# A hybrid layer: two FFNs, gMLP and SSM mixing, gated embedding

A Trainium2 kernel in Tile, and a series of changes to it. Each change is traced through the code, then its result is given.

Weights are cut into units: `load_units` fetches each into a `raw` slot (3), and `split` makes a `hi` (ACT) and a `lo` (DVE) tile from it, with five slots for each. `mm3` multiplies split operands in three TensorE passes into PSUM banks, which ACT and DVE evacuate. Transposes and other side work are put off with `defer` and traced by `tick()` when the modelled matmul time `pe_us` reaches them, or earlier by `need`. The stages are a first FFN, the `zv`, `za` and `zu` blocks, the SSM slices between gate products, the mixing output, a second FFN and a gated embedding. Slots, dependencies and semaphores are derived from the traced accesses; inside `tc.manual_schedule` the named engines keep traced order.

## The inputs

The reference program's inputs, by name, type and shape:

~~~text
x: float32 [1, 1024, 1024]
p: float32 [1, 1, 1024, 256]
ffn1_w_in: float32 [1, 1024, 5632]
ffn1_w_out: float32 [1, 2816, 1024]
ln1_g: float32 [1, 1024]
ln1_b: float32 [1, 1024]
mix_w_in: float32 [1, 1024, 3584]
ssm_lambda_re: float32 [1, 32, 64]
ssm_lambda_im: float32 [1, 32, 64]
ssm_log_dt: float32 [1, 32]
ssm_b_re: float32 [1, 32, 64, 16]
ssm_b_im: float32 [1, 32, 64, 16]
ssm_c_re: float32 [1, 32, 16, 64]
ssm_c_im: float32 [1, 32, 16, 64]
ssm_d: float32 [1, 512]
ssm_glu_w: float32 [1, 512, 512]
ssm_glu_b: float32 [1, 512]
gmlp_ln_g: float32 [1, 512]
gmlp_ln_b: float32 [1, 512]
gmlp_w_s: float32 [1, 8, 128, 128]
gmlp_b_s: float32 [1, 8, 128]
up_a: float32 [1, 512, 1024]
up_b: float32 [1, 512, 1024]
mix_w_out: float32 [1, 1024, 1024]
ln2_g: float32 [1, 1024]
ln2_b: float32 [1, 1024]
ffn2_w_in: float32 [1, 1024, 5632]
ffn2_w_out: float32 [1, 2816, 1024]
ln3_g: float32 [1, 1024]
ln3_b: float32 [1, 1024]
ple_w_proj: float32 [1, 256, 1024]
ple_w_gate: float32 [1, 1024, 1024]
~~~

## The kernel

This version passes the check below. Parts that the changes do not touch are left out, as marked.

~~~python
import math
from contextlib import ExitStack
import concourse.bass as bass
import concourse.tile as tile
from concourse import mybir
from concourse.masks import make_identity
from concourse._compat import with_exitstack
F32 = mybir.dt.float32
F32R = mybir.dt.float32r
I32 = mybir.dt.int32
AF = mybir.ActivationFunctionType
ALU = mybir.AluOpType
PSUM = bass.MemoryType.PSUM
DRAM = bass.MemoryType.DRAM
P = 128
T = 1024
D = 1024
NT = T // P
KD = D // P
FF = 2816
NF = FF // P
LGRP = 4
FGRP = 2
NG = 32
CH = 16
NS = 64
QS = 8
NCK = T // QS
DS = NG * CH
HEADS = 8
HD = 64
CHUNK = 128
EPS = 1e-5
ALPHA = 2.0 ** 0.25
WBUFS = 5
LN_US = 13.0
RAWBUFS = 3
AHEAD = 3
MAGIC = 12582912.0
@with_exitstack
def hybrid_layer(ctx, tc, t, out):
    nc = tc.nc
    DVE, ACT, POOL, PE = nc.vector, nc.scalar, nc.gpsimd, nc.tensor
    def pool(name, bufs=1, side="left", **kw):
        return tc.tile_pool(name=name, bufs=bufs, side=side, **kw)
    const = ctx.enter_context(pool("const"))
    wraw_p = ctx.enter_context(pool("wraw", RAWBUFS))
    wsp_p = ctx.enter_context(pool("wsp", WBUFS))
    ps = ctx.enter_context(tc.tile_pool(name="ps", bufs=6, space=PSUM))
    pst = ctx.enter_context(tc.tile_pool(name="pst", bufs=2, space=PSUM))
    dram = ctx.enter_context(tc.tile_pool(name="dram", bufs=1, space=DRAM))
    def bank(name):
        return ps.tile([P, 512], F32, name=name, tag="mm")
    def tbank(name):
        return pst.tile([P, 512], F32, name=name, tag="tr")
    def split(hi, lo, src):
        ACT.copy(out=hi, in_=src)
        DVE.tensor_sub(out=lo, in0=src, in1=hi.bitcast(F32))
    pe_us = [0.0]
    put_off = []
    def defer(us, key, fn):
        put_off.append((pe_us[0] + us, key, fn))
    def run_due(due):
        i = 0
        while i < len(put_off):
            if due(put_off[i]):
                put_off.pop(i)[2]()
                i = 0
            else:
                i += 1
    def tick():
        run_due(lambda e: e[0] <= pe_us[0])
    def need(*keys):
        run_due(lambda e: e[1] in keys)
    units, unit_at = [], {}
    made = {}
    def add_unit(key, pieces):
        unit_at[key] = len(units)
        units.append((key, pieces))
    def cols(w, c0, n):
        return w[:, c0:c0 + n].rearrange("(k p) c -> p k c", p=P)
    def ffn_units(nm, w_in, w_out):
        def io(f):
            add_unit((nm, "g", f), [(0, 1024, cols(w_in, f * P, P))])
            add_unit((nm, "u", f), [(0, 1024, cols(w_in, FF + f * P, P))])
        def oo(f):
            add_unit((nm, "o", f), [(0, 1024, w_out[f * P:(f + 1) * P, :])])
        for step in ffn_steps():
            if step[0] == "h":
                io(step[1])
            else:
                for f in step[1]:
                    oo(f)
# ... lines 94 to 111 left out
    ffn_units("f1", w1i, w1o)
    for nm, c0 in (("zv", 2 * DS), ("za", 0), ("zu", DS)):
        for q in range(4):
            add_unit((nm, q), [(0, 1024, wm[q * 256:(q + 1) * 256, c0:c0 + 512].rearrange("(k p) c -> p k c", p=P))])
    for m in range(KD):
        for nm, c0 in (("ga", 3 * DS), ("gb", 3 * DS + D)):
            add_unit((nm, m), [(0, 1024, cols(wm, c0 + m * P, P))])
    for q in range(2):
        add_unit(("gl", q), [(0, 1024, t["ssm_glu_w"][0][q * 256:(q + 1) * 256, :].rearrange("(k p) c -> p k c", p=P))])
    def up_steps():
        steps = []
        for m in range(KD):
            steps.append(("h", m))
            if m in (2, 4):
                steps.append(("o", [m - 2, m - 1]))
        steps.append(("o", list(range(4, KD))))
        return steps
    for step in up_steps():
        if step[0] == "h":
            m = step[1]
            add_unit(("up", m), [(0, 512, cols(upa, m * P, P)), (512, 512, cols(upb, m * P, P))])
        else:
            for m in step[1]:
                add_unit(("mo", m), [(0, 1024, wmo[m * P:(m + 1) * P, :])])
# ... lines 136 to 142 left out
    def load_units(upto):
        while len(loaded) <= min(upto, len(units) - 1):
            i = len(loaded)
            raw = wraw_p.tile([P, 1024], F32, name=f"wr{i}", tag="raw")
            for o, n, src in units[i][1]:
                dst = raw[:, o:o + n]
                if len(src.shape) == 3:
                    dst = dst.rearrange("p (k c) -> p k c", c=src.shape[2])
                nc.sync.dma_start(out=dst, in_=src)
            loaded.append(raw)
    n_split = [0]
    def make_units(upto):
        while n_split[0] <= min(upto, len(units) - 1):
            i = n_split[0]
            load_units(i)
            hi = wsp_p.tile([P, 1024], F32R, name=f"wh{i}", tag="hi")
            lo = wsp_p.tile([P, 1024], F32R, name=f"wl{i}", tag="lo")
            split(hi, lo, loaded[i])
            made[units[i][0]] = (hi, lo)
            n_split[0] += 1
            load_units(i + RAWBUFS)
    def unit(key, inner):
        i = unit_at[key]
        make_units(i + (0 if i < 4 else AHEAD))
        hi, lo = made.pop(key)
        v = lambda a: a.rearrange("p (k c) -> p k c", c=inner)
        return v(hi), v(lo)
    ident = const.tile([P, P], F32, name="ident")
    make_identity(nc, ident)
    def load_ln(p, g, b, n, nm):
        gt = p.tile([P, n], F32, name=f"lng_{nm}", tag="lng")
        bt = p.tile([P, n], F32, name=f"lnb_{nm}", tag="lnb")
        gbT = p.tile([P, 2, n // P], F32, name=f"lnT_{nm}", tag="lnT")
        for i, (w, v) in enumerate(((gt, g), (bt, b))):
            nc.gpsimd.dma_start(out=w, in_=v[0].partition_broadcast(P))
            nc.gpsimd.dma_start(out=gbT[:, i, :], in_=v[0].rearrange("(k p) -> p k", p=P), allow_slow_non_contiguous=True)
        return gt, bt, gbT
    small = ctx.enter_context(pool("small", 3))
    def normalize(y, n, nm):
        nst = n // 512
        st = small.tile([P, 2, 6], F32, name=f"st_{nm}", tag="st")
        for i in range(nst):
            DVE.bn_stats(out=st[:, i, :], in_=y[:, i * 512:(i + 1) * 512])
        mv = small.tile([P, 2], F32, name=f"mv_{nm}", tag="mv")
        DVE.bn_aggr(out=mv, in_=st[:, :nst, :].rearrange("p a b -> p (a b)"))
        r = small.tile([P, 4], F32, name=f"rs_{nm}", tag="rs")
        h, rv, w = r[:, 0:1], r[:, 1:2], r[:, 2:3]
        DVE.tensor_scalar(out=h, in0=mv[:, 1:2], scalar1=EPS, scalar2=0.5, op0=ALU.add, op1=ALU.mult)
        DVE.tensor_scalar(out=rv.bitcast(I32), in0=h.bitcast(I32), scalar1=-0.5,
                          scalar2=float(0x5F3759DF - (1 << 22) - (1 << 31)), op0=ALU.mult, op1=ALU.add)
        for _ in range(3):
            DVE.scalar_tensor_tensor(out=w, in0=rv, scalar=h, in1=rv, op0=ALU.mult, op1=ALU.mult)
            DVE.scalar_tensor_tensor(out=rv, in0=w, scalar=-1.5, in1=rv, op0=ALU.add, op1=ALU.mult)
        DVE.tensor_scalar(out=y, in0=y, scalar1=mv[:, 0:1], scalar2=rv, op0=ALU.subtract, op1=ALU.mult)
    def to_T(src, xh, xl, tt, nm, tmp=None, gbT=None):
        for q in range(2):
            tb = tbank(f"xt_{nm}_{tt}_{q}")
            for i in range(4):
                k = 4 * q + i
                PE.transpose(tb[:, i * P:(i + 1) * P], src[:, k * P:(k + 1) * P], ident)
            if gbT is not None:
                xf = tmp.tile([P, 512], F32, name=f"xf_{nm}_{tt}_{q}", tag="sg")
                for i in range(4):
                    k = 4 * q + i
                    ACT.activation(out=xf[:, i * P:(i + 1) * P], in_=tb[:, i * P:(i + 1) * P], func=AF.Identity,
                                   scale=gbT[:, 0, k:k + 1], bias=gbT[:, 1, k:k + 1])
                tb = xf
            split(xh[:, 4 * q:4 * q + 4, tt * P:(tt + 1) * P], xl[:, 4 * q:4 * q + 4, tt * P:(tt + 1) * P],
                  tb.rearrange("p (k c) -> p k c", c=P))
    def norm_tile(xa, tt, xh, xl, nm, tmp, gb):
        y = xa[:, tt, :]
        normalize(y, D, f"{nm}_{tt}")
        def rest():
            to_T(y, xh, xl, tt, nm, tmp, gb[2])
            POOL.tensor_tensor(out=y, in0=y, in1=gb[0], op=ALU.mult)
            POOL.tensor_tensor(out=y, in0=y, in1=gb[1], op=ALU.add)
            if nm == "x1":
                nc.gpsimd.dma_start(out=x1_d[tt], in_=y)
        defer(LN_US, ("x", tt), rest)
    def keep_busy(n):
        idle = bank("idle")
        for _ in range(n):
            PE.matmul(idle[:, 0:P], lhsT=ident, rhs=ident, start=True, stop=True)
    def mm3(acc, a, b, start, stop):
        (ah, al), (bh, bl) = a, b
        PE.matmul(acc, lhsT=ah, rhs=bh, start=start, stop=False)
        PE.matmul(acc, lhsT=ah, rhs=bl, start=False, stop=False)
        PE.matmul(acc, lhsT=al, rhs=bh, start=False, stop=stop)
        pe_us[0] += 3 * 0.216 * bh.shape[-1] / 512
    def three(acc, terms):
        n = len(terms)
        for i, (a, b) in enumerate(terms):
            tick()
            mm3(acc, a, b, i == 0, i == n - 1)
    def at(w, *ix):
        return w[0][ix], w[1][ix]
    def snake(accs, n, lhs, rhs, done):
        order = list(range(0, n, 2))
        if snaked[0]:
            order.reverse()
        snaked[0] = not snaked[0]
        for q in order:
            for i, acc in enumerate(accs):
                tick()
                for k in (q, q + 1):
                    mm3(acc, lhs(i, k), rhs(k), k == order[0], k == order[-1] + 1)
                if q == order[-1]:
                    done(i, acc)
    snaked = [False]
    def ffn(nm, xh, xl, xa, gp, tmp, after, hooks={}):
        g_t, w_t = {}, {}
        def hidden(f, halves):
            for f, h in halves:
                if h == 0:
                    w_t[f] = {}
                    g_t[f] = gp.tile([P, 2, T], F32R, name=f"g_{nm}_{f}", tag="g")
# ... lines 259 to 261 left out
                for acc, k in ((pg, "g"), (pu, "u")):
                    if h == 0:
                        w_t[f][k] = unit((nm, k, f), P)
                    w = w_t[f][k]
                    for i in range(2) if (nm, f, h) == ("f1", 0, 0) and acc is pg else (None,):
                        o = slice(512) if i is None else slice(256 * i, 256 * i + 256)
                        c = slice(512 * h + (o.start or 0), 512 * h + o.stop)
                        need(*[("x", j) for j in range(c.start // P, c.stop // P)])
                        three(acc[:, o], [(at(w, slice(None), k), (xh[:, k, c], xl[:, k, c])) for k in range(KD)])
                sg = tmp.tile([P, 512], F32, name=f"sg_{nm}_{f}_{h}", tag="sg")
                ACT.activation(out=sg, in_=pg, func=AF.Silu)
                gf = tmp.tile([P, 512], F32, name=f"gf_{nm}_{f}_{h}", tag="gf")
# ... lines 274 to 277 left out
        for si, step in enumerate(steps):
            if step[0] == "h":
                f = step[1]
                with tc.manual_schedule(engines={ACT.engine, DVE.engine}) if (nm, f) == ("f1", 0) else ExitStack():
                    hidden(f, ((0, 0), (1, 0), (0, 1), (1, 1)) if f == 0 else ((f, 0), (f, 1)) if f > 1 else ())
                if f in hooks:
                    hooks[f]()
            else:
                fs = step[1]
                out_products([(g_t.pop(f), unit((nm, "o", f), T)) for f in fs], xa, first,
                             after if si == len(steps) - 1 else None, f"{nm}_{fs[0]}")
                first = False
    def out_products(pairs, xa, first, after, nm):
        for tt in range(NT):
            tick()
            po = [bank(f"po_{nm}_{tt}_{dh}") for dh in range(2)]
            for i, (g, w) in enumerate(pairs):
                for dh in range(2):
                    mm3(po[dh], (g[:, 0, tt * P:(tt + 1) * P], g[:, 1, tt * P:(tt + 1) * P]),
                        at(w, slice(None), 0, slice(dh * 512, (dh + 1) * 512)), i == 0, i == len(pairs) - 1)
            for dh in range(2):
                ds_ = slice(dh * 512, (dh + 1) * 512)
                if first:
                    DVE.scalar_tensor_tensor(out=xa[:, tt, ds_], in0=xa[:, tt, ds_], scalar=ALPHA, in1=po[dh],
                                             op0=ALU.mult, op1=ALU.add)
                else:
                    DVE.tensor_tensor(out=xa[:, tt, ds_], in0=xa[:, tt, ds_], in1=po[dh], op=ALU.add)
            if after is not None:
                after(tt)
    par = {}
    xt_stack = ExitStack()
    xt_p = xt_stack.enter_context(pool("xt1", side="right"))
    xh = xt_p.tile([P, KD, T], F32R, name="xh")
    xl = xt_p.tile([P, KD, T], F32R, name="xl")
    x1_d = dram.tile([NT, P, D], F32, name="x1_d")
    xa_stack = ExitStack()
    if True:
        xa_p = xa_stack.enter_context(pool("xa1", side="right"))
        xa = xa_p.tile([P, NT, D], F32, name="xa1")
        x_v = t["x"][0].rearrange("(n p) d -> n p d", p=P)
        with tc.manual_schedule(engines={nc.sync.engine, nc.scalar.engine, nc.vector.engine}):
# ... lines 319 to 322 left out
            warm = const.tile([P, 1], F32, name="warm")
            ACT.activation(out=warm, in_=ident[:, 0:1], func=AF.Silu)
            keep_busy(7)
            to_T(xa[:, 0, :], xh, xl, 0, "x0")
            keep_busy(2)
            to_T(xa[:, 1, :], xh, xl, 1, "x0")
            keep_busy(6)
            make_units(0)
        for tt in range(2, NT):
            defer(0.8 * tt - 1.0 if tt < 4 else 1.4 * tt, ("x", tt), lambda tt=tt: to_T(xa[:, tt, :], xh, xl, tt, "x0"))
        for i, us in ((1, 3.0), (2, 9.0), (3, 14.0)):
            defer(us, "w", lambda i=i: make_units(i))
        tmp = xa_stack.enter_context(pool("t1", 2, side="right"))
        with pool("g1", 4) as gp:
            gb = []
            prm = ssm_params(nc, const, pool, t, ident, tbank, par, xl[:, 0, T - 48:].bitcast(F32).rearrange("p (a b) -> p a b", a=3),
                             lambda: tc.manual_schedule(engines={POOL.engine}))
            def after1(tt):
                norm_tile(xa, tt, xh, xl, "x1", tmp, gb)
            ffn("f1", xh, xl, xa, gp, tmp, after1,
                {1: lambda: next(prm), 3: lambda: next(prm),
                 6: lambda: gb.extend(load_ln(xa_stack.enter_context(pool("ln1", side="right")), t["ln1_g"], t["ln1_b"], D, "1"))})
    sig_d = dram.tile([KD, 2, P, 2, 512], F32, name="sig_d")
    slots_stack = ExitStack()
    z1 = slots_stack.enter_context(pool("z1"))
    def z_block(nm, lhs, evac):
        us = [unit((nm, q), 512) for q in range(4)]
        for half in range(2):
            need(*[("x", 4 * half + i) for i in range(4)])
            accs = [bank(f"p{nm}_{4 * half + i}") for i in range(4)]
            snake(accs, KD, lambda i, k: (lhs(xh, k, 4 * half + i), lhs(xl, k, 4 * half + i)),
                  lambda k: at(us[k // 2], slice(None), k % 2), lambda i, acc: evac(4 * half + i, acc))
    with ExitStack() as mx:
        nat = lambda a, k, tt: a[:, k, tt * P:(tt + 1) * P]
        strided = lambda a, k, s: a[:, k, :].rearrange("p (c s) -> p s c", s=QS)[:, s, :]
        v = z1.tile([P, NT, 512], F32, name="v", tag="z")
        last = {}
        def ev_v(tt, pz):
            ACT.activation(out=v[:, tt, :], in_=pz, func=AF.Gelu_apprx_tanh)
            normalize(v[:, tt, :], 512, f"v_{tt}")
            last["v"] = DVE.tensor_tensor(out=v[:, tt, :], in0=v[:, tt, :], in1=gbv[0], op=ALU.mult)
            last["p"] = POOL.tensor_tensor(out=v[:, tt, :], in0=v[:, tt, :], in1=gbv[1], op=ALU.add)
        with pool("lnv", side="right") as lnp:
            gbv = load_ln(lnp, t["gmlp_ln_g"], t["gmlp_ln_b"], 512, "v")
            z_block("zv", nat, ev_v)
        xa_stack.close()
        z2 = slots_stack.enter_context(pool("z2"))
        mp = mx.enter_context(pool("mp"))
        sigp = mx.enter_context(pool("sigp", 2))
        wst = mp.tile([P, HEADS, CHUNK], F32, name="wst")
        bst = mp.tile([P, HEADS], F32, name="bst")
        nc.gpsimd.dma_start(out=bst, in_=t["gmlp_b_s"][0].rearrange("h t -> t h"), allow_slow_non_contiguous=True)
        wsn = wraw_p.tile([P, 1024], F32, name="wsn", tag="raw").rearrange("p (h s) -> p h s", s=CHUNK)
        nc.gpsimd.dma_start(out=wsn, in_=t["gmlp_w_s"][0].rearrange("h t s -> t h s"))
        POOL.affine_select(out=wsn, in_=wsn, pattern=[[0, HEADS], [-1, CHUNK]], compare_op=ALU.is_ge, fill=0.0,
                           base=0, channel_multiplier=1)
        def ws_T(q):
            tb = tbank(f"ws_{q}")
            for i in range(4):
                PE.transpose(tb[:, i * P:(i + 1) * P], wsn[:, 4 * q + i, :], ident)
            ACT.copy(out=wst[:, 4 * q:4 * q + 4, :], in_=tb.rearrange("p (h s) -> p h s", s=CHUNK))
        for q in range(2):
            defer(50.0, ("ws", q), lambda q=q: ws_T(q))
        za = z2.tile([P, NG, QS, CH], F32, name="za", tag="za")
        def ev_a(s, pz):
            last["a"] = ACT.copy(out=za[:, :, QS - 1 - s, :], in_=pz.rearrange("p (g i) -> p g i", i=CH))
        z_block("za", strided, ev_a)
        xg = z2.tile([P, NG, NCK], F32, name="xg", tag="zb")
        def xg_T(q):
            tb = tbank(f"xg_{q}")
            for i in range(4):
                PE.transpose(tb[:, i * P:(i + 1) * P], za[:, 4 * q + i, :, :].rearrange("p s i -> p (s i)"), ident)
            (ACT.copy if q % 2 else DVE.tensor_copy)(out=xg[:, 4 * q:4 * q + 4, :], in_=tb.rearrange("p (g c) -> p g c", c=NCK))
        for q in range(NG // 4):
            defer(3.0 + 1.3 * q, ("xg", q), lambda q=q: xg_T(q))
        u = z2.tile([P, NT, 512], F32, name="u", tag="za")
        z_block("zu", nat, lambda tt, pz: ACT.activation(out=u[:, tt, :], in_=pz, func=AF.Gelu_apprx_tanh))
        need(("ws", 0), ("ws", 1))
        for h in range(HEADS):
            pb = bank(f"pb_{h}")
            pbv = pb.rearrange("p (c d) -> p c d", d=HD)
            uh = u[:, :, h * HD:(h + 1) * HD]
            PE.matmul(pbv, lhsT=wst[:, h, :], rhs=v[:, :, h * HD:(h + 1) * HD], start=True, stop=True)
            DVE.scalar_tensor_tensor(out=uh, in0=pbv, scalar=bst[:, h:h + 1], in1=uh, op0=ALU.add, op1=ALU.mult)
        y = z1.tile([P, QS, DS], F32, name="y", tag="z")
        def gate(m, gi, h):
            nm = ("ga", "gb")[gi]
            if h == 0:
                gate_w[0] = unit((nm, m), P)
            w = gate_w[0]
            hs = slice(h * 512, (h + 1) * 512)
            pg = bank(f"p{nm}_{m}_{h}")
            three(pg, [((w[0][:, k, :], w[1][:, k, :]), (xh[:, k, hs], xl[:, k, hs])) for k in range(KD)])
            sg = sigp.tile([P, 512], F32, name=f"sg_{nm}_{m}_{h}", tag="sig")
            ACT.activation(out=sg, in_=pg, func=AF.Sigmoid)
            nc.scalar.dma_start(out=sig_d[m, h, :, gi, :], in_=sg)
        gate_w = [None]
        need(*[("xg", q) for q in range(NG // 4)])
        ssm_stack = ExitStack()
        slices = ssm_slices(nc, ssm_stack.enter_context(pool("ssm")), bank, tbank, par, ident, xg, y, defer, need)
        n_slices = 8
        yg = {}
        def y_T(j, q):
            tb = tbank(f"yt_{j}_{q}")
            for i in range(4):
                PE.transpose(tb[:, i * P:(i + 1) * P], y[:, 4 * q + i, j * P:(j + 1) * P], ident)
            v_ = lambda a: a[:, j, :].rearrange("p (c s) -> p s c", s=QS)[:, 4 * q:4 * q + 4, :]
            split(v_(yg["h"]), v_(yg["l"]), tb.rearrange("p (s c) -> p s c", c=NCK))
        for i in range(4 * KD):
            if i % 3 == 0 and i // 3 <= n_slices:
                with ExitStack() as st:
                    for ins in last.values() if i == 0 else ():
                        st.enter_context(tc.issue_after(ins.ins))
                    more = next(slices, None) is not None
                if not more:
                    ssm_stack.close()
                    glp = mx.enter_context(pool("glp"))
                    for s in range(QS):
                        ACT.activation(out=y[:, s, :], in_=y[:, s, :], func=AF.Gelu_apprx_tanh)
                    yg["h"] = z2.tile([P, 4, T], F32R, name="ygh", tag="zb")
                    yg["l"] = glp.tile([P, 4, T], F32R, name="ygl")
                    for j in range(8):
                        defer(9.0 + 1.6 * j, ("y", j), lambda j=j: y_T(j // 2, j % 2))
            gate(i // 4, (i // 2) % 2, i % 2)
        need(*[("y", j) for j in range(8)])
        xt_stack.close()
        xa_p = ctx.enter_context(pool("xa2", side="right"))
        xa = xa_p.tile([P, NT, D], F32, name="xa2")
        ab_stack = ExitStack()
        yb_p = ab_stack.enter_context(pool("yb", side="right"))
        ybh = yb_p.tile([P, 4, T], F32R, name="ybh")
        ybl = yb_p.tile([P, 4, T], F32R, name="ybl")
        def yb_T(h, j):
            tb = tbank(f"yb_{h}_{j}")
            for i in range(4):
                PE.transpose(tb[:, i * P:(i + 1) * P], u[:, 4 * h + i, j * P:(j + 1) * P], ident)
            hs = slice(h * 512, (h + 1) * 512)
            split(ybh[:, j, hs], ybl[:, j, hs], tb)
        wgl = [unit(("gl", q), DS) for q in range(2)]
        for j in range(8):
            defer(1.0 + 2.4 * j, ("yb", j), lambda j=j: yb_T(j // 4, j % 4))
        ya = z1.tile([P, 4, T], F32, name="ya", tag="z")
        for h in range(2):
            hs = slice(h * 512, (h + 1) * 512)
            for j in range(4):
# ... lines 468 to 471 left out
                sg = glp.tile([P, 512], F32, name=f"glu_{h}_{j}", tag=f"glu{j % 2}")
                ACT.activation(out=sg, in_=pg, func=AF.Sigmoid, bias=par["glu_b"][:, j:j + 1])
                POOL.tensor_tensor(out=ya[:, j, hs], in0=yg["h"][:, j, hs].bitcast(F32), in1=yg["l"][:, j, hs].bitcast(F32), op=ALU.add)
                DVE.tensor_tensor(out=ya[:, j, hs], in0=ya[:, j, hs], in1=sg, op=ALU.mult)
    ya_p = ab_stack.enter_context(pool("ya", side="right"))
    yah = ya_p.tile([P, 4, T], F32R, name="yah")
    yal = ya_p.tile([P, 4, T], F32R, name="yal")
# ... lines 479 to 483 left out
    for tt in range(NT):
        nc.gpsimd.dma_start(out=xa[:, tt, :], in_=x1_d[tt])
    tmp = ctx.enter_context(pool("t2", 2))
    lnp = ctx.enter_context(pool("ln2"))
    with pool("mx", 4) as gp:
        gb = load_ln(lnp, t["ln2_g"], t["ln2_b"], D, "2")
        need(*[("yb", j) for j in range(8)])
        mixed = {}
        first = True
        steps = up_steps()
        for si, step in enumerate(steps):
            if step[0] == "h":
                m = step[1]
                w = unit(("up", m), P)
                mt = gp.tile([P, 2, T], F32R, name=f"mix_{m}", tag="g")
                mixed[m] = mt
                hh = [slice(h * 512, (h + 1) * 512) for h in range(2)]
                sg = [[tmp.tile([P, 512], F32, name=f"s{nm}_{m}_{h}", tag=tg) for nm, tg in (("ga", "sg"), ("gb", "gf"))]
# ... lines 502 to 506 left out
                for gi, (yh, yl) in ((1, (ybh, ybl)), (0, (yah, yal))):
                    for h, hs in enumerate(hh):
                        three(acc[h][gi], [(at(w, slice(None), 4 * gi + k), (yh[:, k, hs], yl[:, k, hs])) for k in range(4)])
                for h, hs in enumerate(hh):
                    for gi in (1, 0):
# ... lines 512 to 514 left out
            else:
                ms = step[1]
                last = si == len(steps) - 1
                if last:
                    ab_stack.close()
                    xt_p = ctx.enter_context(pool("xt2", side="right"))
                    xh = xt_p.tile([P, KD, T], F32R, name="xh2")
                    xl = xt_p.tile([P, KD, T], F32R, name="xl2")
                def after2(tt):
                    norm_tile(xa, tt, xh, xl, "x2", tmp, gb)
                out_products([(mixed.pop(m), unit(("mo", m), T)) for m in ms], xa, first, after2 if last else None,
                             f"mo_{ms[0]}")
                first = False
    with pool("g2", 4) as gp:
        gb3 = []
        def after3(tt):
            norm_tile(xa, tt, xh, xl, "x3", tmp, gb3)
        ffn("f2", xh, xl, xa, gp, tmp, after3, {4: lambda: gb3.extend(load_ln(lnp, t["ln3_g"], t["ln3_b"], D, "3"))})
    with pool("pl") as pp_, pool("plt", 4) as plt_p:
        pr = pp_.tile([P, NT, 256], F32, name="pr")
        nc.sync.dma_start(out=pr, in_=t["p"][0, 0].rearrange("(n p) d -> p n d", p=P))
        pth = pp_.tile([P, 2, T], F32R, name="pth")
        ptl = pp_.tile([P, 2, T], F32R, name="ptl")
        def p_T(q, k):
            tb = tbank(f"pt_{k}_{q}")
            for i in range(4):
                PE.transpose(tb[:, i * P:(i + 1) * P], pr[:, 4 * q + i, k * P:(k + 1) * P], ident)
            split(pth[:, k, q * 512:(q + 1) * 512], ptl[:, k, q * 512:(q + 1) * 512], tb)
        for q in range(2):
            for k in range(2):
                defer(6.0 + 20.0 * q + 1.5 * k, ("p", q), lambda q=q, k=k: p_T(q, k))
        for dh in range(2):
            ds_ = slice(dh * 512, (dh + 1) * 512)
            us = [unit(("pg", dh, q), 512) for q in range(4)]
            wp = unit(("pp", dh), 512)
            for t0 in range(0, NT, 2):
                need(*[("x", t0 + i) for i in range(2)])
                cut = lambda a, i, k: a[:, k, (t0 + i) * P:(t0 + i + 1) * P]
                accs = [bank(f"ppg_{dh}_{t0 + i}") for i in range(2)]
                gates = []
                def gated(i, acc):
                    sg = plt_p.tile([P, 512], F32, name=f"ple_{dh}_{t0 + i}", tag="sg")
                    ACT.activation(out=sg, in_=acc, func=AF.Sigmoid)
                    gates.append(sg)
                def add(i, acc):
                    tt = t0 + i
                    sg = gates[i]
                    DVE.tensor_tensor(out=sg, in0=sg, in1=acc, op=ALU.mult)
                    DVE.tensor_tensor(out=sg, in0=sg, in1=xa[:, tt, ds_], op=ALU.add)
                    nc.scalar.dma_start(out=out[0, tt * P:(tt + 1) * P, ds_], in_=sg)
                snake(accs, KD, lambda i, k: (cut(xh, i, k), cut(xl, i, k)), lambda k: at(us[k // 2], slice(None), k % 2), gated)
                need(("p", t0 // 4))
                accs = [bank(f"ppp_{dh}_{t0 + i}") for i in range(2)]
                for i in range(2):
                    three(accs[i], [((cut(pth, i, k), cut(ptl, i, k)), at(wp, slice(None), k)) for k in range(2)])
                    add(i, accs[i])
def ssm_params(nc, const, pool, t, ident, tbank, par, after, manual):
    DVE, ACT, POOL, PE = nc.vector, nc.scalar, nc.gpsimd, nc.tensor
    NP_ = NG // 2
    def keep(nm, shape):
        par[nm] = const.tile(shape, F32, name=f"par_{nm}")
        return par[nm]
    with pool("sprm") as sp:
        w = sp.tile([P, 40, NP_], F32, name="sprm_w")
        used = [0]
        def new():
            used[0] += 1
            return w[:, used[0] - 1, :]
        def tt(op, a, b, o=None):
            o = new() if o is None else o
            DVE.tensor_tensor(out=o, in0=a, in1=b, op=op)
            return o
        def tsc(a, s1, op0, s2=None, op1=None, o=None):
            o = new() if o is None else o
            if op1 is None:
                DVE.tensor_scalar(out=o, in0=a, scalar1=s1, scalar2=None, op0=op0)
            else:
                DVE.tensor_scalar(out=o, in0=a, scalar1=s1, scalar2=s2, op0=op0, op1=op1)
            return o
        def stt(a, s, b, op0, op1, o=None):
            o = new() if o is None else o
            DVE.scalar_tensor_tensor(out=o, in0=a, scalar=s, in1=b, op0=op0, op1=op1)
            return o
        mul = lambda a, b, o=None: tt(ALU.mult, a, b, o)
        add = lambda a, b, o=None: tt(ALU.add, a, b, o)
        sub = lambda a, b, o=None: tt(ALU.subtract, a, b, o)
        with manual():
            POOL.tensor_copy(out=w[:, 0:3, :], in_=after)
            lre, lim, ldt = new(), new(), new()
            nc.gpsimd.dma_start(out=lre, in_=t["ssm_lambda_re"][0].rearrange("(t a) p -> (a p) t", a=2),
# ... lines 605 to 611 left out
            bl = sp.tile([P, 2, NP_, CH], F32, name="sprm_b")
            for i, nm in enumerate(("ssm_b_re", "ssm_b_im")):
                nc.gpsimd.dma_start(out=bl[:, i], in_=t[nm][0].rearrange("(t a) p i -> (a p) t i", a=2))
            cl = sp.tile([P, 2, 4, 2, NS], F32, name="sprm_c")
            for i, nm in enumerate(("ssm_c_re", "ssm_c_im")):
                for dup in range(2):
                    nc.gpsimd.dma_start(out=cl[:, i, :, dup, :], in_=t[nm][0].rearrange("(q g) i p -> (g i) q p", q=4))
            dm = keep("dm", [CH, NG, CH])
            nc.gpsimd.dma_start(out=dm.rearrange("p g i -> p (g i)"), in_=t["ssm_d"][0].partition_broadcast(CH))
            POOL.affine_select(out=dm, in_=dm, pattern=[[0, NG], [1, CH]], compare_op=ALU.is_equal, fill=0.0, base=0,
                               channel_multiplier=-1)
            gb = keep("glu_b", [P, 4])
            nc.gpsimd.dma_start(out=gb, in_=t["ssm_glu_b"][0].rearrange("(j p) -> p j", p=P), allow_slow_non_contiguous=True)
        yield
        def rint(a, o=None):
            return tsc(a, MAGIC, ALU.add, -MAGIC, ALU.add, o)
        def exp(x):
# ... lines 629 to 674 left out
        add(a1, a2, ui)
        pw = keep("pw", [P, 2, NP_, QS + 1])
        pr, pi = pw[:, 0], pw[:, 1]
        DVE.memset(pr[:, :, 0:1], 1.0)
# ... lines 679 to 682 left out
        big = sp.tile([P, 2, NP_, CH], F32, name="sprm_big")
        n = 1
        while n < QS:
            shp = [P, NP_, n]
            x1, x2 = big[:, 0, :, 0:n], big[:, 1, :, 0:n]
# ... lines 688 to 704 left out
        for lev in range(-3, 7):
            orr, oi = (rot[:, 0, lev, :], rot[:, 1, lev, :]) if lev >= 0 else (new(), new())
            if lev == -3:
                DVE.tensor_copy(out=orr, in_=cr)
                DVE.tensor_copy(out=oi, in_=ci)
            else:
                mul(cr, cr, b1)
                mul(ci, ci, b2)
# ... lines 713 to 753 left out
def ssm_slices(nc, sp, bank, tbank, par, ident, xg, y, defer, need):
    DVE, ACT, POOL, PE = nc.vector, nc.scalar, nc.gpsimd, nc.tensor
    SL = 2
    SG = 2 * SL
    pw, bb, ct, rot, m8, dm = (par[k] for k in ("pw", "bb", "ct", "rot", "mag8", "dm"))
    wt = sp.tile([P, 2 * SL, 2, P], F32, name="ssm_wt")
    ca = sp.tile([P, 2, SL, 2, QS, CH], F32, name="ssm_ca")
    cbd = sp.tile([P, 2, SL, 2, CH], F32, name="ssm_cbd")
    dmat = sp.tile([P, QS, SG * CH], F32, name="ssm_dmat")
    for z in (wt, ca, cbd, dmat):
        POOL.memset(z, 0.0)
    for sl in range(NG // SG):
        t0 = sl * SL
        tsl = slice(t0, t0 + SL)
        def tmp(nm, n=SL * P):
            return sp.tile([P, n], F32, name=f"ssm_{nm}_{sl}", tag=nm)
        def cmul(eng, or_, oi, ar, ai, br, bi, x1, x2, conj=False):
            eng.tensor_tensor(out=x1, in0=ar, in1=br, op=ALU.mult)
            eng.tensor_tensor(out=x2, in0=ai, in1=bi, op=ALU.mult)
            eng.tensor_tensor(out=or_, in0=x1, in1=x2, op=ALU.add if conj else ALU.subtract)
            eng.tensor_tensor(out=x1, in0=ai, in1=br, op=ALU.mult)
            eng.tensor_tensor(out=x2, in0=ar, in1=bi, op=ALU.mult)
            eng.tensor_tensor(out=oi, in0=x1, in1=x2, op=ALU.subtract if conj else ALU.add)
# ... lines 777 to 781 left out
        qm = sp.tile([P, 2, SL * P], F32, name=f"ssm_q_{sl}", tag="q")
# ... lines 783 to 823 left out
        e = sp.tile([P, 2, SL * P], F32, name=f"ssm_e_{sl}", tag="e")
# ... lines 825 to 837 left out
        def states(sl=sl, t0=t0, tmp=tmp, e=e, er=er, ei=ei, x1=x1, x2=x2):
# ... lines 839 to 844 left out
            bm = sp.tile([P, 2, SL * P], F32, name=f"ssm_bm_{sl}", tag="bm")
            n = SL * P
            cmul(DVE, bm[:, 0, :], bm[:, 1, :], pb[:, 0:n], pb[:, n:2 * n], e[:, 0, :], e[:, 1, :], x1, x2, conj=True)
            gm = sp.tile([P, 2, SL * P], F32, name=f"ssm_gm_{sl}", tag="gm")
# ... lines 849 to 853 left out
            hm = sp.tile([P, 2, SL, P], F32, name=f"ssm_h_{sl}", tag="bm")
# ... lines 855 to 876 left out
_INS = ["x", "p", "ffn1_w_in", "ffn1_w_out", "ln1_g", "ln1_b", "mix_w_in", "ssm_lambda_re", "ssm_lambda_im",
# ... lines 878 to 880 left out
def kernel(**inputs):
# ... lines 882 to 888 left out
    for name in _INS:
        a = _np.ascontiguousarray(inputs[name])
        arrays[f"in_{name}_dram"] = a
        aps[name] = nc.dram_tensor(f"in_{name}_dram", a.shape, _mybir.dt.from_np(a.dtype), kind="ExternalInput").ap()
    out = nc.dram_tensor("out_0_dram", (1, T, D), F32, kind="ExternalOutput").ap()
# ... lines 894 to 898 left out
~~~

## The check

Each version is built for the chip and then run in the instruction-level simulator with its race detector on. The run must end, and the outputs must be finite and agree with the reference within bounds. A version can fail by a data race (a PSUM bank conflict among them), a semaphore race, a deadlock, NaN or inf, wrong values, a read of memory that it has not written, or a refusal by the build. The simulator fills memory that was never written with NaN and refuses most reads of bytes that still belong to an earlier tile. Tile gives a tile its slot at its first write; tiles of one tag take their slots in the order in which the code first writes them, while other ready work may be reordered; a deadlock over slots is found when the kernel is built.

## Change 1, to the kernel above

~~~diff
--- before.py
+++ after.py
@@ -356,13 +356,12 @@
         nat = lambda a, k, tt: a[:, k, tt * P:(tt + 1) * P]
         strided = lambda a, k, s: a[:, k, :].rearrange("p (c s) -> p s c", s=QS)[:, s, :]
         v = z1.tile([P, NT, 512], F32, name="v", tag="z")
-        last = {}
         def ev_v(tt, pz):
             ACT.activation(out=v[:, tt, :], in_=pz, func=AF.Gelu_apprx_tanh)
             normalize(v[:, tt, :], 512, f"v_{tt}")
-            last["v"] = DVE.tensor_tensor(out=v[:, tt, :], in0=v[:, tt, :], in1=gbv[0], op=ALU.mult)
-            last["p"] = POOL.tensor_tensor(out=v[:, tt, :], in0=v[:, tt, :], in1=gbv[1], op=ALU.add)
-        with pool("lnv", side="right") as lnp:
+            DVE.tensor_tensor(out=v[:, tt, :], in0=v[:, tt, :], in1=gbv[0], op=ALU.mult)
+            POOL.tensor_tensor(out=v[:, tt, :], in0=v[:, tt, :], in1=gbv[1], op=ALU.add)
+        with pool("lnv") as lnp:
             gbv = load_ln(lnp, t["gmlp_ln_g"], t["gmlp_ln_b"], 512, "v")
             z_block("zv", nat, ev_v)
         xa_stack.close()
@@ -385,7 +384,7 @@
             defer(50.0, ("ws", q), lambda q=q: ws_T(q))
         za = z2.tile([P, NG, QS, CH], F32, name="za", tag="za")
         def ev_a(s, pz):
-            last["a"] = ACT.copy(out=za[:, :, QS - 1 - s, :], in_=pz.rearrange("p (g i) -> p g i", i=CH))
+            ACT.copy(out=za[:, :, QS - 1 - s, :], in_=pz.rearrange("p (g i) -> p g i", i=CH))
         z_block("za", strided, ev_a)
         xg = z2.tile([P, NG, NCK], F32, name="xg", tag="zb")
         def xg_T(q):
@@ -430,11 +429,7 @@
             split(v_(yg["h"]), v_(yg["l"]), tb.rearrange("p (s c) -> p s c", c=NCK))
         for i in range(4 * KD):
             if i % 3 == 0 and i // 3 <= n_slices:
-                with ExitStack() as st:
-                    for ins in last.values() if i == 0 else ():
-                        st.enter_context(tc.issue_after(ins.ins))
-                    more = next(slices, None) is not None
-                if not more:
+                if next(slices, None) is None:
                     ssm_stack.close()
                     glp = mx.enter_context(pool("glp"))
                     for s in range(QS):
@@ -442,7 +437,7 @@
                     yg["h"] = z2.tile([P, 4, T], F32R, name="ygh", tag="zb")
                     yg["l"] = glp.tile([P, 4, T], F32R, name="ygl")
                     for j in range(8):
-                        defer(9.0 + 1.6 * j, ("y", j), lambda j=j: y_T(j // 2, j % 2))
+                        defer(9.0 + j, ("y", j), lambda j=j: y_T(j // 2, j % 2))
             gate(i // 4, (i // 2) % 2, i % 2)
         need(*[("y", j) for j in range(8)])
         xt_stack.close()
~~~

The change drops the `tc.issue_after` ordering built from `last` around `ssm_slices`, opens the `lnv` pool on the left side, and spaces the deferred `y_T` calls closer together. Two things are to be checked: whether instructions of `ssm_slices` ordered early on an engine never wait on work queued behind them there, and whether `z2` tiles reusing the bytes of `lnv` wait for the last reads of `gbv`.

The diff removes the ordering edges that start at three instructions: the last ACT copy into `za` and the last DVE multiply and POOL add into `v`. No `tc.manual_schedule` on ACT, DVE or POOL is open here: the one around the loads of `x` closes before `ffn` is called, the one in `ffn` closes after the first `hidden` call, the one in `ssm_params` before its first `yield`. `need(*[("xg", q) for q in range(NG // 4)])` makes sure that all eight `xg_T` are traced before the slices start. The four `POOL.memset(z, 0.0)` read nothing and claim only bytes that no open pool holds. An instruction is placed after those it depends on, so an early place leaves nothing it needs behind it.

`lnv` now lies above `z1` and closes before `z2` opens, so `za`, 16 KiB per partition, can start on its bytes. `gbv` is read by eight DVE multiplies and eight POOL adds in `ev_v`, all traced before `ev_a`. Release covers every accessor, so the first copy into `za` waits for those 16, which need only work traced before the `za` block.

Each `y_T` uses one of two `tr` slots, freed by its own `split`.

Verdict: it passes the check.

Result: the version passed the check.

## Change 2, on top of change 1

~~~diff
--- before.py
+++ after.py
@@ -356,12 +356,13 @@
         nat = lambda a, k, tt: a[:, k, tt * P:(tt + 1) * P]
         strided = lambda a, k, s: a[:, k, :].rearrange("p (c s) -> p s c", s=QS)[:, s, :]
         v = z1.tile([P, NT, 512], F32, name="v", tag="z")
+        last = {}
         def ev_v(tt, pz):
             ACT.activation(out=v[:, tt, :], in_=pz, func=AF.Gelu_apprx_tanh)
             normalize(v[:, tt, :], 512, f"v_{tt}")
             DVE.tensor_tensor(out=v[:, tt, :], in0=v[:, tt, :], in1=gbv[0], op=ALU.mult)
             POOL.tensor_tensor(out=v[:, tt, :], in0=v[:, tt, :], in1=gbv[1], op=ALU.add)
-        with pool("lnv") as lnp:
+        with pool("lnv", side="right") as lnp:
             gbv = load_ln(lnp, t["gmlp_ln_g"], t["gmlp_ln_b"], 512, "v")
             z_block("zv", nat, ev_v)
         xa_stack.close()
@@ -394,6 +395,7 @@
             (ACT.copy if q % 2 else DVE.tensor_copy)(out=xg[:, 4 * q:4 * q + 4, :], in_=tb.rearrange("p (g c) -> p g c", c=NCK))
         for q in range(NG // 4):
             defer(3.0 + 1.3 * q, ("xg", q), lambda q=q: xg_T(q))
+        tc.no_sync_barrier()
         u = z2.tile([P, NT, 512], F32, name="u", tag="za")
         z_block("zu", nat, lambda tt, pz: ACT.activation(out=u[:, tt, :], in_=pz, func=AF.Gelu_apprx_tanh))
         need(("ws", 0), ("ws", 1))
@@ -437,7 +439,7 @@
                     yg["h"] = z2.tile([P, 4, T], F32R, name="ygh", tag="zb")
                     yg["l"] = glp.tile([P, 4, T], F32R, name="ygl")
                     for j in range(8):
-                        defer(9.0 + j, ("y", j), lambda j=j: y_T(j // 2, j % 2))
+                        defer(9.0 + 1.6 * j, ("y", j), lambda j=j: y_T(j // 2, j % 2))
             gate(i // 4, (i // 2) % 2, i % 2)
         need(*[("y", j) for j in range(8)])
         xt_stack.close()
~~~

The change adds `tc.no_sync_barrier()` before `u` is created, returns `lnv` to the right side, restores the 1.6 spacing of `y_T`, and adds an unused `last`. Two things are to be checked: whether every `xg_T` read of `za` is traced before the first write of `u`, and whether everything traced before the barrier, including splits for the `zu` units, can get its slot without work traced after it.

The eight `xg_T` calls are deferred by `3.0 + 1.3 * q`, the last by 12.1. One `mm3` over 512 columns adds 0.648, and the first `done` of `zu` comes in the fourth round of `snake`, whose first `tick()` follows 24 `mm3`, or 15.55. `tick()` has traced all eight by then, so every read of `za` precedes the first write of `u`, and that write is what claims the slot. This place holds.

In the `za` block, `us = [unit((nm, q), 512) for q in range(4)]` splits `AHEAD` units on, through `("zu", 2)`, and loads `RAWBUFS` further, through `("gb", 0)`, all before the barrier. Those splits get `hi` slots from `zv` and `za` matmuls, also before it.

`wsn` holds one of three `raw` slots until both `ws_T`, deferred by 50.0; the 64 `mm3` of `za` add 41.5, so both are traced after the barrier. `("zu", 3)` and `("ga", 0)` fill the other two slots, and their splits come with the `zu` units, after the barrier too. The load of `("gb", 0)` needs a slot that only later work frees, and that work stands behind the load.

Verdict: it deadlocks.

Result: the version deadlocked.

~~~text
DeadlockException: Deadlock detected!
Tile wr79_5577 (needed by I-5578, InstDMACopy from kernel.py::151) is waiting for a slot of tag 'raw' of pool 'wraw' (bufs=3); all of that tag's slots are held by wr77_5565, wr78_5571, wsn_5551.
If the tiles on a line above must be live at the same time, raise bufs= for their tag or give some of them another tag.
  line 891, in kernel: with _tile.TileContext(nc) as tc, tc.manual_schedule(engines={nc.tensor.engine}):
~~~

## Change 3, on top of change 1

~~~diff
--- before.py
+++ after.py
@@ -361,7 +361,7 @@
             normalize(v[:, tt, :], 512, f"v_{tt}")
             DVE.tensor_tensor(out=v[:, tt, :], in0=v[:, tt, :], in1=gbv[0], op=ALU.mult)
             POOL.tensor_tensor(out=v[:, tt, :], in0=v[:, tt, :], in1=gbv[1], op=ALU.add)
-        with pool("lnv") as lnp:
+        with pool("lnv", side="right") as lnp:
             gbv = load_ln(lnp, t["gmlp_ln_g"], t["gmlp_ln_b"], 512, "v")
             z_block("zv", nat, ev_v)
         xa_stack.close()
@@ -394,6 +394,7 @@
             (ACT.copy if q % 2 else DVE.tensor_copy)(out=xg[:, 4 * q:4 * q + 4, :], in_=tb.rearrange("p (g c) -> p g c", c=NCK))
         for q in range(NG // 4):
             defer(3.0 + 1.3 * q, ("xg", q), lambda q=q: xg_T(q))
+        tc.no_sync_barrier()
         u = z2.tile([P, NT, 512], F32, name="u", tag="za")
         z_block("zu", nat, lambda tt, pz: ACT.activation(out=u[:, tt, :], in_=pz, func=AF.Gelu_apprx_tanh))
         need(("ws", 0), ("ws", 1))
@@ -437,7 +438,7 @@
                     yg["h"] = z2.tile([P, 4, T], F32R, name="ygh", tag="zb")
                     yg["l"] = glp.tile([P, 4, T], F32R, name="ygl")
                     for j in range(8):
-                        defer(9.0 + j, ("y", j), lambda j=j: y_T(j // 2, j % 2))
+                        defer(9.0 + 1.6 * j, ("y", j), lambda j=j: y_T(j // 2, j % 2))
             gate(i // 4, (i // 2) % 2, i % 2)
         need(*[("y", j) for j in range(8)])
         xt_stack.close()
~~~

The change places `tc.no_sync_barrier()` between the deferral of the `xg_T` calls and the creation of `u`, opens `lnv` on the right side, and spaces `y_T` by 1.6. Two things are to be checked: whether instructions traced before the barrier depend on no slot that only later instructions release, and whether all `xg_T` reads of `za` precede the first write of `u` in the shared slot.

Three `raw` slots serve both the weight loads and `wsn`. `wsn` is written before the `za` block and last read by the two `ws_T`, deferred by 50.0. That block runs 64 `mm3` of 0.648, or 41.5, so both `ws_T` are traced after `tc.no_sync_barrier()` and two slots are left for weights.

Asking for `("za", 3)` runs `make_units` three units on, to `("zu", 2)`, and each split ends with `load_units(i + RAWBUFS)`. Before the barrier the loads of `("zu", 3)`, `("ga", 0)` and `("gb", 0)` are therefore traced, while the splits of these three are not; they follow the `zu` requests behind it. The first two loads fill both slots. The third waits for one of them or for `wsn`, and each is released only by work behind the barrier. That work may not be placed before the third load, so the circle is closed at build.

The `xg_T` reads are due by 12.1, and the last `tick()` before the first write of `u` follows 24 `mm3`, or 15.55. They precede that write; this place holds.

Verdict: it deadlocks.

Result: the version deadlocked.

~~~text
DeadlockException: Deadlock detected!
Tile wr79_5577 (needed by I-5578, InstDMACopy from kernel.py::151) is waiting for a slot of tag 'raw' of pool 'wraw' (bufs=3); all of that tag's slots are held by wr77_5565, wr78_5571, wsn_5551.
If the tiles on a line above must be live at the same time, raise bufs= for their tag or give some of them another tag.
  line 890, in kernel: with _tile.TileContext(nc) as tc, tc.manual_schedule(engines={nc.tensor.engine}):
~~~

## Change 4, to the kernel above

~~~diff
--- before.py
+++ after.py
@@ -34,7 +34,7 @@
 ALPHA = 2.0 ** 0.25
 WBUFS = 5
 LN_US = 13.0
-RAWBUFS = 3
+RAWBUFS = 2
 AHEAD = 3
 MAGIC = 12582912.0
 @with_exitstack
@@ -163,7 +163,7 @@
             load_units(i + RAWBUFS)
     def unit(key, inner):
         i = unit_at[key]
-        make_units(i + (0 if i < 4 else AHEAD))
+        make_units(i + (1 if i < 2 else AHEAD))
         hi, lo = made.pop(key)
         v = lambda a: a.rearrange("p (k c) -> p k c", c=inner)
         return v(hi), v(lo)
@@ -194,8 +194,8 @@
             DVE.scalar_tensor_tensor(out=w, in0=rv, scalar=h, in1=rv, op0=ALU.mult, op1=ALU.mult)
             DVE.scalar_tensor_tensor(out=rv, in0=w, scalar=-1.5, in1=rv, op0=ALU.add, op1=ALU.mult)
         DVE.tensor_scalar(out=y, in0=y, scalar1=mv[:, 0:1], scalar2=rv, op0=ALU.subtract, op1=ALU.mult)
-    def to_T(src, xh, xl, tt, nm, tmp=None, gbT=None):
-        for q in range(2):
+    def to_T(src, xh, xl, tt, nm, tmp=None, gbT=None, qs=(0, 1)):
+        for q in qs:
             tb = tbank(f"xt_{nm}_{tt}_{q}")
             for i in range(4):
                 k = 4 * q + i
@@ -213,12 +213,13 @@
         y = xa[:, tt, :]
         normalize(y, D, f"{nm}_{tt}")
         def rest():
-            to_T(y, xh, xl, tt, nm, tmp, gb[2])
+            to_T(y, xh, xl, tt, nm, tmp, gb[2], (1,))
             POOL.tensor_tensor(out=y, in0=y, in1=gb[0], op=ALU.mult)
             POOL.tensor_tensor(out=y, in0=y, in1=gb[1], op=ALU.add)
             if nm == "x1":
                 nc.gpsimd.dma_start(out=x1_d[tt], in_=y)
-        defer(LN_US, ("x", tt), rest)
+        defer(LN_US, ("x", tt), lambda: to_T(y, xh, xl, tt, nm, tmp, gb[2], (0,)))
+        defer(LN_US + 1.9, ("x", tt), rest)
     def keep_busy(n):
         idle = bank("idle")
         for _ in range(n):
~~~

The change sets `RAWBUFS` to 2, lets `unit` split further ahead from the first units on, and defers the two halves of `to_T` in `norm_tile` separately. Two things are to be checked: whether `wraw_p` still supplies every weight load while `wsn` holds a slot until `ws_T`, and whether each early split's `wsp_p` slot is freed without ACT or DVE work ordered after that split.

Until both `ws_T` have read `wsn`, one of two `raw` slots is left for weights. ACT and DVE are under no `tc.manual_schedule` there, and the split that frees that slot never reads `wsn`. Loads go through singly; this place holds.

The pair `(0, 0)` in `hidden` adds 16 `mm3` of 0.324 and eight of 0.648. Its last `tick()` sees 9.72, while `to_T` for tile 7 is due at 1.4 * 7 = 9.8, so it is not yet traced. Next, `unit` for `("f1", "g", 1)`, index at least 2, runs `make_units` with `AHEAD` and traces the sixth split. Only the following `tick()` traces tile 7. Under `tc.manual_schedule(engines={ACT.engine, DVE.engine})`, tile 7's `ACT.copy` stands behind the sixth split's.

That split needs one of five `hi` slots. All five tiles have reads left for tokens 512 to 1023: the `f` = 0 and 1 weights at `h` = 1, the fifth in a later step. Those reads need tile 7's columns 896 to 1023, whose copy is behind the waiting split. Unsplit units then fill both `raw` slots, so the next load waits too.

Verdict: it deadlocks.

Result: the version deadlocked.

~~~text
DeadlockException: Deadlock detected!
Tile wr7_351 (needed by I-352, InstDMACopy from kernel.py::151) is waiting for a slot of tag 'raw' of pool 'wraw' (bufs=2); all of that tag's slots are held by wr5_339, wr6_345.
Tile wh5_347 (needed by I-349, InstTensorCopy from kernel.py::57) is waiting for a slot of tag 'hi' of pool 'wsp' (bufs=5); all of that tag's slots are held by wh0_154, wh1_172, wh2_254, wh3_335, wh4_341.
If the tiles on a line above must be live at the same time, raise bufs= for their tag or give some of them another tag.
  line 895, in kernel: with _tile.TileContext(nc) as tc, tc.manual_schedule(engines={nc.tensor.engine}):
~~~
